# A change to a kernel

A Trainium2 kernel in raw Bass. Each change is traced through the code before it is run; then its result is given, and at the end why.

## The inputs

From the reference program:

~~~python
D_MODEL = 1024
BATCH = 1
SEQ = 256
DEPTH = 2
GRID_W = 64
CTX_LEN = 256
N_MIXERS = 2
RET_HEADS = 4
RET_QK_DIM = D_MODEL // RET_HEADS
RET_V_DIM = 2 * D_MODEL // RET_HEADS
RET_CHUNK = 128
NAT_HEAD_DIM = 32
NAT_HEADS = D_MODEL // NAT_HEAD_DIM
NAT_WIN_ROWS = 8
NAT_WIN_COLS = 16
MLP_HIDDEN = 4 * D_MODEL
ROPE_BASE = 10000.0
LN_EPS = 1e-5
DN_ALPHA = (2.0 * DEPTH) ** 0.25
DN_BETA = (8.0 * DEPTH) ** -0.25
N_RET_LAYERS = (DEPTH + 1) // 2
N_NAT_LAYERS = DEPTH // 2
PLE_DIM = 256
D_FF = 2752
M_HEADS = 4
M_HEAD_DIM = 256
M_WIDTH = M_HEADS * M_HEAD_DIM
M_CHUNK = 64
CONV_K = 4
A_Q_HEADS = 16
A_KV_HEADS = 4
A_HEAD_DIM = 64
A_GROUP = A_Q_HEADS // A_KV_HEADS
A_WIDTH = A_Q_HEADS * A_HEAD_DIM
A_KV_WIDTH = A_KV_HEADS * A_HEAD_DIM
WINDOW = 128
A_BLOCK = 128
EPS = 1e-6
N_IN = 4 * M_WIDTH + 2 * M_HEADS + A_WIDTH + 2 * A_KV_WIDTH + 2 * D_MODEL
_drawn_inputs = setup_inputs
def setup_inputs(seed=0):
    out = dict(first_inputs(seed))
    for name, value in second_inputs(seed + 1).items():
        if name != "x":
            out[name + "_2"] = value
    return out
def setup_inputs(seed=0):
    import zlib
    import numpy as np
    out = dict(_drawn_inputs(seed))
    spreads = {}
    factors = {'ada_b': 3.061,
     'nat_rpb': 8.0,
     'ffn1_norm_2': 3.969,
     'mix_norm_2': 3.4,
     'm_conv_b_2': 52.312,
     'm_igate_b_2': 200.0,
     'm_out_norm_2': 5.407,
     'a_q_norm_2': 8.0,
     'a_k_norm_2': 8.0,
     'a_sinks_2': 39.318,
     'ffn2_norm_2': 4.056,
     'ple_norm_2': 36.355}
    for name, (base, spread) in spreads.items():
        noise = np.random.default_rng([zlib.crc32(name.encode()), seed]).standard_normal(out[name].shape)
        drawn = base * np.exp(spread * noise) if base else spread * noise
        out[name] = jnp.asarray(drawn.astype(out[name].dtype))
    for name, factor in factors.items():
        out[name] = (out[name] * factor).astype(out[name].dtype)
    return out
~~~

## The kernel

This version passes the check below. Parts that the changes do not touch are left out, as marked.

~~~python
from contextlib import ExitStack
import numpy as np
import concourse.bass as bass
from concourse import mybir
F32 = mybir.dt.float32
F32R = mybir.dt.float32r
ALU = mybir.AluOpType
ACT = mybir.ActivationFunctionType
AX = mybir.AxisListType.X
P = 128
D = 1024
KT = D // P
T = 256
TT = T // P
BANK = 512
# ... lines 16 to 31 left out
MLP_CHUNKS = 4
# ... lines 33 to 35 left out
MH = 4
# ... lines 37 to 39 left out
AHD = 64
CONV_K = 4
BIG = -1e30
RING = 3
N_LAYER_DMAS = 14
BLOCK = 2048
O_QK, O_V, O_O, O_I, O_AQ, O_AK, O_GM, O_GA = 0, 2048, 3072, 4096, 4104, 5128, 5640, 6664
C_ID, C_ROPE, C_WIN, C_PAIR, C_HEAD, C_ABS, C_REL, C_MF, C_MB, C_TRI = 0, 128, 264, 328, 330, 334, 718, 1102, 1486, 1870
# ... lines 48 to 56 left out
def constants():
# ... lines 58 to 70 left out
    c[0:4, C_PAIR:C_PAIR + 2] = np.tile(np.eye(2), (2, 1))
# ... lines 72 to 83 left out
    def __init__(self, sem, name, loop, unit=1):
        self.sem, self.name, self.loop, self.unit = sem, name, loop, unit
        self.sent = self.taken = 0
    def up(self):
        self.sent += self.unit
        return self.unit
    def at(self, value):
        assert value > 0, self.name
        i, step = self.loop.get("i"), PER_LAYER.get(self.name, 0)
        return value if i is None or not step else i * step + value
    def now(self):
        return self.at(self.sent)
    def next(self, n=1):
        self.taken += n * self.unit
        return self.at(self.taken)
def build(nc, a, out, upto=99, counts=None):
    loop = {}
    with ExitStack() as ctx:
        def sb(name, shape, dt=F32):
            return ctx.enter_context(nc.sbuf_tensor(name, shape, dt))
        signals = {}
        def signal(name, unit=1):
            signals[name] = Signal(ctx.enter_context(nc.semaphore(name)), name, loop, unit)
            return signals[name]
        psum = ctx.enter_context(nc.psum_tensor("psum", [P, 8, BANK], F32))
        raw = sb("raw", [P, RING, BLOCK])
        wgt_hi = sb("wgt_hi", [P, RING, BLOCK], F32R)
        wgt_lo = sb("wgt_lo", [P, RING, BLOCK], F32R)
        X = sb("X", [P, 4, D])
        xh = sb("xh", [P, KT, 2 * T], F32R)
        xl = sb("xl", [P, KT, 2 * T], F32R)
        yh = sb("yh", [P, 4096], F32R)
        yl = sb("yl", [P, 4096], F32R)
        W = sb("W", [P, 13200])
# ... lines 118 to 133 stand in the diff
        act_part = signal("act_part")
        dve_part = signal("dve_part")
        act_own = signal("act_own")
        dve_own = signal("dve_own")
        pool_own = signal("pool_own")
        high_done = signal("high_done")
        split_done = signal("split_done")
        x_ready = signal("x_ready")
# ... lines 142 to 154 left out
        raw_in = [signal(f"raw_in{s}", 16) for s in range(RING)]
# ... lines 156 to 166 left out
        units = {}
        blocks, split_blocks = [], []
# ... lines 169 to 171 left out
        def open_unit(pe, key, owner):
            b = min((k for k in range(8) if not bank["last"][k] or "full" in units[bank["last"][k]]),
                    key=lambda k: units[bank["last"][k]]["full"] if bank["last"][k] else 0)
            if bank["last"][b]:
                last = units[bank["last"][b]]
                pe.wait_ge(freed[last["owner"]].sem, freed[last["owner"]].at(last["freed"]))
            assert key not in units, key
            units[key] = {"bank": b, "owner": owner}
            bank["last"][b] = key
            return psum[:, b, :]
        def close_unit(key, ins):
            u = units[key]
            owned[u["owner"]] += 1
            u["freed"] = owned[u["owner"]]
            ins.then_inc(psum_full.sem, psum_full.up())
            u["full"] = psum_full.sent
            u["need"] = len(split_blocks)
        def out_of(key):
            return freed[units[key]["owner"]].sem
        def emptied(key):
            return freed[units[key]["owner"]].at(units[key]["freed"])
        def filled(key):
            return psum_full.at(units[key]["full"])
# ... lines 195 to 209 stand in the diff
            split_blocks[s]["release"] = (weights_used, weights_used.sent) if key is None else (psum_full, units[key]["full"])
        def wblock(w, k0, kn, c0, cn):
            return lambda i: w[k0 * P:(k0 + kn) * P, c0:c0 + cn].rearrange("(k p) n -> p k n", p=P)
        def lblock(w, k0, kn, c0, cn):
            return lambda i: w[i][k0 * P:(k0 + kn) * P, c0:c0 + cn].rearrange("(k p) n -> p k n", p=P)
        def view(lo, a_, b_):
            return W[:, lo:lo + a_ * b_].rearrange("p (a b) -> p a b", a=a_)
        gate_b, ln_gb = view(0, 2, D), view(2048, 2, D)
        r_tab, r_strip = view(2048, 4, 384), view(3584, 2, 384)
# ... lines 219 to 225 stand in the diff
        n_prob, n_probT = view(10240, N_BUFS, 512), X[:, 2:4, :].rearrange("p a (b n) -> p (a b) n", n=512)
        nat_steps = [(qt, h) for h in range(NAT_HEADS) for qt in range(TT)]
        tri = W[:, 0:384]
        l_rows, sink, gbias = W[:, 12976:13104], W[:, 13104:13120], W[:, 13120:13128]
# ... lines 230 to 258 left out
        block = ctx.enter_context(nc.Block())
        start = {}
        @block.tensor
        def _(pe):
            def mm(o, l, r, start_, stop):
                return pe.matmul(o, l, r, start=start_, stop=stop, skip_group_check=True)
# ... lines 265 to 268 left out
            def transposes(key, owner, tiles):
                o = open_unit(pe, key, owner)
                at = 0
                for t in tiles:
                    n, m = t.shape
                    ins = pe.transpose(o[0:m, at:at + n], t, ident[0:n, 0:n])
                    at += n
                close_unit(key, ins)
            def tokens_by_features(name, kts, col0, ncols, tts, oh, ol, owner, mkblock, split_k=None, after=None, ready=None):
                split_k = split_k or [(k, min(4, kts - k)) for k in range(0, kts, 4)]
                for c in range(ncols // BANK):
                    outs = {}
                    for k0, kn_ in split_k:
                        wh, wl, n = take_block(pe, mkblock(k0, kn_, col0 + c * BANK, BANK))
# ... lines 283 to 299 left out
            def features_by_tokens(name, col0, ntiles, n_tok, owner, mkblock, base=0, after=None, ready=None):
                for g in range(ntiles // 2):
                    wh, wl, n = take_block(pe, mkblock(0, KT, col0 + g * 2 * P, 2 * P))
                    for j in range(2):
                        key = (name, base + 2 * g + j)
                        o = open_unit(pe, key, owner)
                        for kt in range(KT):
                            if ready and g == j == 0:
                                pe.wait_ge(out_of(ready(kt)), emptied(ready(kt)))
                            ins = mm3(o[:, 0:n_tok], wh[:, kt, j * P:(j + 1) * P], wl[:, kt, j * P:(j + 1) * P],
                                      xh[:, kt, 0:n_tok], xl[:, kt, 0:n_tok], kt == 0, kt == KT - 1)
                        close_unit(key, ins)
# ... lines 312 to 346 stand in the diff
                        o = open_unit(pe, key, "act")
                        for j in range(4):
                            col = mod[:, layer, part, 4 * c + j, s:s + 1]
# ... lines 350 to 356 left out
                return lambda kt: (name, kt // per)
# ... lines 358 to 398 stand in the diff
                    n = T if s < 2 else 2 * T
                    o = open_unit(pe, ("rs", h, s), "dve")
# ... lines 401 to 408 stand in the diff
                    if tt < 2:
                        pairs = [(s, rs[:, s, tt * P:(tt + 1) * P]) for s in range(4)]
                    else:
                        pairs = [(s, rs[:, s + 2, (tt - 2) * P:(tt - 1) * P]) for s in (2, 3)]
# ... lines 413 to 418 stand in the diff
                pe.wait_ge(out_of(("ro", h, 3)), emptied(("ro", h, 3)))
# ... lines 420 to 425 left out
            pe.wait_ge(x_ready.sem, x_ready.next(4))
            mlp(0, range(4), features_of("h0m", X, range(4)))
# ... lines 428 to 437 stand in the diff
                if qt == 0:
                    pe.wait_ge(q_ready.sem, q_ready.next())
                o = open_unit(pe, ("ns", n), "act")
# ... lines 441 to 488 left out
            def feed_forward(n, ready):
                gate, up, down = (a[f"ffn{n}_w_{x}_2"] for x in ("gate", "up", "down"))
                for g in range(FF_GROUPS):
                    cn, at = (2 * P, P) if g < FF_GROUPS - 1 else (D_FF - 2 * P * g, P // 2)
                    outs = {}
                    for half, w in ((0, gate), (1, up)):
                        wh, wl, s = take_block(pe, lblock(w, 0, KT, g * 2 * P, cn))
# ... lines 496 to 511 left out
                def rows(k0, kn_, c0, cn):
# ... lines 513 to 518 left out
            def hybrid_layer():
# ... lines 520 to 523 left out
                wb = lambda *k: lblock(w, *k)
                ready = normed("mx")
                for g in range(8):
                    wh, wl, s = take_block(pe, wb(0, KT, O_QK + g * 2 * P, 2 * P))
# ... lines 528 to 536 left out
                wh, wl, s = take_block(pe, wb(0, KT, O_I, 2 * MH))
# ... lines 538 to 651 left out
                wh, wl, s = take_block(pe, lblock(a["ple_proj_w_2"], 0, 2, 0, D))
# ... lines 653 to 660 left out
            with pe.Fori(0, DEPTH) as i:
                loop["i"] = i
                pe.wait_ge(act_out.sem, act_out.at(owned["act"]))
                pe.wait_ge(dve_out.sem, dve_out.at(owned["dve"]))
# ... lines 665 to 669 left out
        def _(act):
            def act_(o, i, f=ACT.Copy, **k):
                return nc.scalar.activation(o, i, f, **k)
            def operand(key, dst, affine=()):
                act.wait_ge(psum_full.sem, filled(key))
                o = bank_of(key)
                for n, (c, sc, sh) in enumerate(affine):
                    ins = act_(o[:, c[0]:c[1]], o[:, c[0]:c[1]], ACT.Identity, scale=sc, bias=sh)
                if affine:
                    ins.then_inc(act_own.sem, act_own.up())
# ... lines 680 to 686 stand in the diff
                    if streams == 2:
                        operand((name, kt), xh[:, kt, :],
                                [((s * T, (s + 1) * T), m(1, s), m(0, s)) for s in range(2)])
                    elif kt % 2:
                        k0 = kt - 1
# ... lines 692 to 706 stand in the diff
                for s in range(streams):
                    for c in range(2):
                        act.wait_ge(psum_full.sem, filled(("gate", layer, part, s, c)))
                        o = bank_of(("gate", layer, part, s, c))
                        act_(gate_b[:, s, c * BANK:(c + 1) * BANK], o).then_inc(act_out.sem, act_out.up())
# ... lines 712 to 720 stand in the diff
                    act_(o, o, ACT.Relu).then_inc(act_own.sem, act_own.up())
                    act.wait_ge(act_own.sem, act_own.now())
                    act_(o, o, ACT.Square).then_inc(act_own.sem, act_own.up())
# ... lines 724 to 731 stand in the diff
                    src = a["nat_rpb"][0, h]
                    src = bass.AP(src.tensor, src.offset + (5 - rr) * NAT_BIAS_COLS + 15 - (GRID_W - 1),
                                  [[1, GRID_W], [NAT_BIAS_COLS, 6], [1, GRID_W]])
                    act.dma_start(dst, src).then_inc(bias_in[h % 2].sem, bias_in[h % 2].up())
            for r, x, n in ((0, a["c"], 8), (8, a["c_ctx"].unsqueeze(0), 8), (16, a["ada_b"][0:1], 48), (64, a["ada_b"][1:2], 48)):
                act.dma_start(W[r:r + n, 0:P], x.rearrange("a (r n) -> (a r) n", n=P)).then_inc(rows_in.sem, rows_in.up())
            act.dma_start(cst[:, :], a["consts"][:, 0:C_ABS]).then_inc(const_in.sem, const_in.up())
            act.dma_start(small[:, 0:8], a["ret_decay"].rearrange("a b h -> a (b h)").to_broadcast([P, 8])).then_inc(decay_in.sem, decay_in.up())
            act.dma_start(X[:, 0:TT, :], a["x"][0].rearrange("(t p) n -> p t n", p=P)).then_inc(x_in.sem, x_in.up())
            act.dma_start(X[:, TT:2 * TT, :], a["ctx"][0].rearrange("(t p) n -> p t n", p=P)).then_inc(x_in.sem, x_in.up())
# ... lines 742 to 753 stand in the diff
                    act.wait_ge(dve_part.sem, dve_part.next())
# ... lines 755 to 761 left out
                act_(r_exp[:, 3, :], r_tab[:, 1, :], ACT.Exp, scale=b_pos, bias=b256).then_inc(act_part.sem, act_part.up())
                for name, dst in (("rq", rq), ("rk", rk)):
                    for d in range(2):
# ... lines 765 to 768 left out
                        if prev in units:
                            act.wait_ge(out_of(prev), emptied(prev))
                        sw = r_swap[:, d, :]
# ... lines 772 to 782 stand in the diff
                if h == 0:
# ... lines 784 to 792 left out
            for t in range(KT):
                act.wait_ge(psum_full.sem, filled(("nq", t)))
                act_(rows_of(nq[:, t, :]), turned(bank_of(("nq", t))[:, 0:T]), scale=NAT_HD ** -0.5).then_inc(act_out.sem, act_out.up())
# ... lines 796 to 808 stand in the diff
                    qt, h = nat_steps[n]
                    c = 32 * qt + h
                    act.wait_ge(dve_part.sem, dve_part.next())
                    if n >= N_BUFS:
                        act.wait_ge(psum_full.sem, psum_full.at(units[("nt", n - N_BUFS)]["full"]))
                    o = psum[:, units[("ns", n)]["bank"], :]
                    act_(n_prob[:, n % N_BUFS, :], o, ACT.Exp, bias=small[:, 192 + c:193 + c],
                                      accum_out=small[:, 256 + c:257 + c]).then_inc(act_out.sem, act_out.up())
# ... lines 817 to 819 left out
                if 0 <= m < n_steps:
# ... lines 821 to 824 left out
                    act_(n_probT[:, m % N_BUFS, :], bank_of(("nt", m))).then_inc(act_out.sem, act_out.up())
                m = n - N_LAG
                if m >= 0 and m % 8 == 7:
                    kt = m // 8
                    act.wait_ge(psum_full.sem, filled(("no", kt)))
                    act_(rows_of(yh[:, kt * T:(kt + 1) * T]), turned(bank_of(("no", kt))[:, 0:T])).then_inc(act_part.sem, act_part.up())
# ... lines 831 to 858 left out
            def hybrid_layer():
# ... lines 860 to 934 left out
                for n in range(len(a_groups) + LAG):
# ... lines 936 to 940 left out
                            act.wait_ge(psum_full.sem, psum_full.at(units[("at", n - A_BUFS)]["full"]))
# ... lines 942 to 950 left out
                    if m >= 0 and units[("at", m)]["owner"] == "act":
                        act.wait_ge(psum_full.sem, filled(("at", m)))
# ... lines 953 to 955 left out
                        act_(a_buf(a_probT, m), bank_of(("at", m))).then_inc(act_out.sem, act_out.up())
# ... lines 957 to 964 left out
                for c in range(2):
                    for tt in range(TT):
                        act.wait_ge(psum_full.sem, filled(("pg", c, tt)))
                        act_(sig_g[:, tt, c * BANK:(c + 1) * BANK], bank_of(("pg", c, tt)), ACT.Sigmoid).then_inc(act_out.sem, act_out.up())
# ... lines 969 to 975 left out
        def _(dve):
            v = nc.vector
            split = {"next": 0, "limit": start["split"]}
            def keep_up(key, ahead=2):
                u = units[key]
                while split["next"] < min(u["need"] + ahead, split["limit"]):
                    s = split["next"]
                    b = split_blocks[s]["block"]
                    split["next"] += 1
                    size = b["size"]
                    dve.wait_ge(raw_in[b["slot"]].sem, raw_in[b["slot"]].at(b["landed"]))
                    if s - RING >= split["base"]:
                        sig, val = split_blocks[s - RING]["release"]
                        dve.wait_ge(sig.sem, sig.at(val))
                    r = raw[:, b["slot"], :size]
                    v.tensor_copy(wgt_hi[:, s % RING, :size], r).then_inc(high_done.sem, high_done.up())
                    dve.wait_ge(high_done.sem, high_done.now())
                    v.tensor_tensor(wgt_lo[:, s % RING, :size], r, wgt_hi[:, s % RING, :size], ALU.subtract).then_inc(split_done.sem, split_done.up())
            split["base"] = 0
            def low(key, dst_lo, dst_hi, ahead=2):
# ... lines 996 to 998 left out
                dve.wait_ge(act_part.sem, act_part.next())
                n = int(np.prod(dst_lo.shape[1:]))
                v.tensor_tensor(dst_lo, like(o[:, 0:n], dst_lo), dst_hi, ALU.subtract).then_inc(dve_out.sem, dve_out.up())
            def like(o, dst):
                return o if len(dst.shape) == 2 else o.rearrange("p (a b) -> p a b", a=dst.shape[1])
            def low_scaled(key, cols, lo, hi):
# ... lines 1005 to 1007 left out
                dve.wait_ge(act_part.sem, act_part.next())
# ... lines 1009 to 1011 left out
                ins.then_inc(dve_out.sem, dve_out.up())
            def low_x(name, tts):
                for u in range(KT // (4 // len(tts))):
                    if len(tts) == 4:
# ... lines 1016 to 1030 stand in the diff
                ins.then_inc(dve_own.sem, dve_own.up())
                dve.wait_ge(dve_own.sem, dve_own.now())
            def add_gated(key, tt, c, gate, ahead=2):
# ... lines 1034 to 1038 left out
                v.tensor_tensor(o, o, gate_b[:, s, c * BANK:(c + 1) * BANK], ALU.mult).then_inc(dve_own.sem, dve_own.up())
                dve.wait_ge(dve_own.sem, dve_own.now())
                x = X[:, tt, c * BANK:(c + 1) * BANK]
                v.tensor_tensor(x, o, x, ALU.add).then_inc(dve_out.sem, dve_out.up())
            def add_and_norm(tts, key, gate):
                stats = small[:, 32:32 + 12 * len(tts)].rearrange("p (t s) -> p t s", t=len(tts))
                for c in range(2):
                    for tt in tts:
                        add_gated(key(c, tt), tt, c, gate, 2 - 2 * c)
                        x, st, mv = X[:, tt, :], stats[:, tt, :], small[:, 80 + 2 * tt:82 + 2 * tt]
                        dve.wait_ge(dve_out.sem, dve_out.now())
                        v.bn_stats(st[:, 6 * c:6 * c + 6], X[:, tt, c * BANK:(c + 1) * BANK]).then_inc(dve_own.sem, dve_own.up())
# ... lines 1051 to 1055 left out
                        v.tensor_scalar(small[:, 88 + tt:89 + tt], mv[:, 1:2], LN_EPS, None, ALU.add).then_inc(var_ready.sem, var_ready.up())
                        if tt == tts[0]:
                            dve.wait_ge(ln_in.sem, ln_in.next(2))
                        v.scalar_tensor_tensor(out=x, in0=x, scalar=mv[:, 0:1], in1=ln_gb[:, 0, :],
                                               op0=ALU.subtract, op1=ALU.mult).then_inc(dve_own.sem, dve_own.up())
                        dve.wait_ge(dve_own.sem, dve_own.now())
                        dve.wait_ge(rstd_dve.sem, rstd_dve.next())
                        v.scalar_tensor_tensor(out=x, in0=x, scalar=small[:, 92 + tt:93 + tt], in1=ln_gb[:, 1, :],
                                               op0=ALU.mult, op1=ALU.add).then_inc(x_ready.sem, x_ready.up())
            def mlp(layer, tts):
                n = len(tts) * P
                for c in range(MLP_CHUNKS):
# ... lines 1068 to 1070 left out
                    if c == MLP_CHUNKS - 1:
                        add_and_norm(tts, lambda g, tt: (("down", layer, c), g, tt), gate)
                    else:
# ... lines 1074 to 1081 stand in the diff
            dve.wait_ge(act_part.sem, act_part.next())
            v.tensor_copy(vt[:, 0:112], o[:, 0:112]).then_inc(dve_out.sem, dve_out.up())
            dve.wait_ge(dve_out.sem, dve_out.now())
# ... lines 1085 to 1095 stand in the diff
            for h in range(RET_HEADS):
                dve.wait_ge(act_part.sem, act_part.next())
                v.tensor_tensor(r_exp[:, 0, :], r_exp[:, 0, :], r_tab[:, 2, :], ALU.mult)
                v.tensor_tensor(r_exp[:, 1, :], r_exp[:, 1, :], r_tab[:, 3, :], ALU.mult)
                v.tensor_tensor(r_exp[:, 2, :], r_exp[:, 2, :], r_exp[:, 3, :], ALU.add).then_inc(dve_own.sem, dve_own.up())
# ... lines 1101 to 1104 left out
                for name, dst in (("rq", rq), ("rk", rk)):
                    for d in range(2):
# ... lines 1107 to 1109 left out
                        dve.wait_ge(act_part.sem, act_part.next())
# ... lines 1111 to 1121 left out
                        v.tensor_tensor(lat, lat, sw, ALU.add).then_inc(dve_out.sem, dve_out.up())
                for s in range(4):
# ... lines 1124 to 1128 left out
                    strip = r_strip[:, 0 if s < 2 else 1, lo:lo + T]
                    ins = v.tensor_tensor(rs[:, s, :], o[:, 0:T], strip, ALU.mult)
# ... lines 1131 to 1137 stand in the diff
                    dve.wait_ge(psum_full.sem, filled(("ro", h, tt)))
                    o = bank_of(("ro", h, tt))
# ... lines 1140 to 1143 left out
                    ins = v.bn_aggr(mv[:, 2 * tt:2 * tt + 2], st[:, 6 * tt:6 * tt + 6])
# ... lines 1145 to 1150 stand in the diff
                    ins = v.tensor_scalar(o, o, mv[:, 2 * tt:2 * tt + 1], small[:, 92 + tt:93 + tt], ALU.subtract, ALU.mult)
# ... lines 1152 to 1154 left out
                for tt in range(4):
                    dve.wait_ge(out_of((("rg", h), 0, tt)), emptied((("rg", h), 0, tt)))
                    o = psum[:, units[("ro", h, tt)]["bank"], :]
                    v.tensor_tensor(rg[:, tt, :], o, rg[:, tt, :], ALU.mult).then_inc(dve_out.sem, dve_out.up())
# ... lines 1159 to 1170 left out
            v.memset(small[:, 321:322], 0.0).then_inc(tab_free.sem, tab_free.up())
# ... lines 1172 to 1179 stand in the diff
                if this:
                    qt, h = nat_steps[n]
                    keep_up(("ns", n))
# ... lines 1183 to 1188 left out
                    v.tensor_tensor(rows4(o[:, 0:T]), rows4(o[:, 0:T]), b, ALU.add).then_inc(dve_own.sem, dve_own.up())
# ... lines 1190 to 1264 left out
            def hybrid_layer():
# ... lines 1266 to 1369 left out
                for name in (("aq", 0), ("aq", 1), ("ak", 0)):
                    for tt in range(TT):
# ... lines 1372 to 1383 left out
                        if name[0] == "aq":
                            dst = qn[:, tt, name[1] * BANK:(name[1] + 1) * BANK].rearrange("p (h d) -> p h d", d=AHD)
                            v.tensor_tensor(dst, x, r, ALU.mult).then_inc(dve_out.sem, dve_out.up())
                        else:
                            dst = kn[:, tt, :].rearrange("p (h b d) -> p h b d", b=2, d=AHD)
# ... lines 1389 to 1392 left out
                for n in range(len(a_groups) + N_LAG):
# ... lines 1394 to 1414 left out
                        dve.wait_ge(psum_full.sem, filled(("at", m)))
# ... lines 1416 to 1418 left out
                        v.tensor_copy(a_buf(a_probT, m), bank_of(("at", m))).then_inc(dve_out.sem, dve_out.up())
                    done = n - N_LAG
                    if done >= 0:
# ... lines 1422 to 1424 left out
                        if m % per == per - 1:
# ... lines 1426 to 1436 left out
                            dst = U[:, qt, u * BANK:(u + 1) * BANK].rearrange("p (h d) -> p h d", h=8)
# ... lines 1438 to 1477 left out
        def _(pool):
# ... lines 1479 to 1489 left out
            def load_vectors(layer):
                rows = [(V_FFN1, "ffn1_norm_2"), (V_MIX, "mix_norm_2"), (V_CW, "m_conv_w_2"), (V_CB, "m_conv_b_2"),
# ... lines 1492 to 1546 left out
        def _(sp):
            def load(n):
                b = blocks[n]
                if n >= RING:
# ... lines 1551 to 1557 stand in the diff
            if upto >= 1:
                assert all(blocks[start["blocks"] - 1 - k]["release"][0] is split_done for k in range(RING))
# ... lines 1560 to 1565 left out
                sp.wait_ge(dve_out.sem, end)
                sp.wait_ge(lay_in.sem, 16 * N_LAYER_DMAS * (1 + DEPTH))
            else:
                sp.wait_ge(x_ready.sem, x_ready.sent)
# ... lines 1570 to 1592 left out
~~~

## The check

Each version is built for the chip and then run in the instruction-level simulator with its race detector on. The run must end, and the outputs must be finite and agree with the reference within bounds. A version can fail by a data race, a semaphore race, a deadlock, NaN or inf, wrong values, a read of memory that it has not written, or a refusal by the build. The simulator fills memory that was never written with NaN and refuses most reads of bytes that still belong to an earlier tile. The race detector takes semaphore waits and drains, with what follows from them, as order. Queue order serves between TensorE's matmuls and transposes, except in the row-tile case below; on another engine it does not order a compute instruction's write after an earlier compute instruction's read, whatever the distance. It also counts as data races, when nothing orders them, two engines on one PSUM bank and 32-partition quadrant, reads included; two matmuls from different row tiles of one tiling mode into one bank and quadrant; and two Pool instructions in which different Q7 cores both read or both write the same 16 partitions, the cores being counted from each operand's start partition. A wait on an engine's compute instruction covers its earlier compute instructions. Most reads of SBUF or PSUM bytes last written under another tensor's name are refused, padding included.

## Change 1, to the kernel above

~~~diff
--- before.py
+++ after.py
@@ -118,16 +118,13 @@
         cst = sb("cst", [P, C_ABS])
         vt = sb("vt", [P, P])
         mod = sb("mod", [P, DEPTH, 6, KT, 2])
-        silc = sb("silc", [P, KT, 2])
-        sil4 = sb("sil4", [P, KT, 4], F32R)
+        silc = sb("silc", [P, 48])
         small = sb("small", [P, 352])
         yh_pad, yl_pad = xh[0:P // 2, 5, T:2 * T], xl[0:P // 2, 5, T:2 * T]
         ident = cst[:, C_ID:C_ID + P]
-        pair_sum = cst[0:4, C_PAIR:C_PAIR + 2]
         U = X[:, 2:4, :]
         psum_full = signal("psum_full")
         weights_used = signal("weights_used")
-        rows_used = signal("rows_used")
         values_done = signal("values_done")
         act_out = signal("act_out")
         dve_out = signal("dve_out")
@@ -195,15 +192,23 @@
         def bank_of(key):
             return psum[:, units[key]["bank"], :]
         def take_block(pe, source):
+            s, block = len(split_blocks), fetch(source)
+            block["release"] = (split_done, s + 1)
+            split_blocks.append({"block": block, "release": None})
+            view = lambda t: t[:, s % RING, :block["size"]].rearrange("p (a b) -> p a b", a=block["shape"][1])
+            pe.wait_ge(split_done.sem, split_done.at(s + 1))
+            return view(wgt_hi), view(wgt_lo), s
+        def fetch(source):
             n, shape = len(blocks), source(0).shape
             slot = n % RING
             raw_in[slot].sent += 16
-            blocks.append({"index": n, "source": source, "shape": shape, "size": shape[1] * shape[2], "slot": slot,
-                           "landed": raw_in[slot].sent, "release": (split_done, n + 1)})
-            split_blocks.append({"block": blocks[n], "release": None})
-            view = lambda t: t[:, slot, :blocks[n]["size"]].rearrange("p (a b) -> p a b", a=shape[1])
-            pe.wait_ge(split_done.sem, split_done.at(n + 1))
-            return view(wgt_hi), view(wgt_lo), n
+            blocks.append({"index": n, "source": source, "shape": shape, "size": int(np.prod(shape[1:])), "slot": slot,
+                           "landed": raw_in[slot].sent, "release": None})
+            return blocks[n]
+        def take_raw(pe, source):
+            block = fetch(source)
+            pe.wait_ge(raw_in[block["slot"]].sem, raw_in[block["slot"]].at(block["landed"]))
+            return raw[:, block["slot"], :block["size"]], block
         def release(s, ins=None, key=None):
             if key is None:
                 ins.then_inc(weights_used.sem, weights_used.up())
@@ -219,7 +224,9 @@
         rq, rk = view(4352, 2, 2 * T), view(5376, 2, 2 * T)
         rv, rg, rs = view(6400, 4, RET_V), view(8448, 4, RET_V), view(10496, 6, T)
         r_exp, r_swap = view(10496, 4, 384), view(12032, 2, T)
-        mod_rows = [W[0:4, 12544:12544 + BANK], W[0:4, 10240:10240 + BANK]]
+        mod_rows = [W[:, 12544:12544 + BANK], W[:, 10240:10240 + BANK]]
+        ada_pair = (1, 2, 2, None)
+        ada_at = ([(0, 1), (2, 3), (4, 5), (6, 7)], [(0,), (1,), (2,), (3,)], [(4,), (5,), (6,), (7,)], [()] * 4)
         nq, nk, nv = view(0, KT, T), view(2048, KT, 2 * T), view(6144, 4, D)
         n_bias = view(12288, 2, 384)
         n_q = view(11776, 2, T)
@@ -312,35 +319,25 @@
                     release(n, key=key)
                     if after:
                         after(g)
-            def modulation(layer, part, n):
-                c, half = n // 2, n % 2
-                wh, wl, s = take_block(pe, wblock(a["ada_w"][layer], 4 * half, 4, part * D + c * BANK, BANK))
-                key = ("modr", layer, part, c)
-                o = open_unit(pe, key, "act") if half == 0 else bank_of(key)
-                for k in range(4):
-                    kt = 4 * half + k
-                    mm(o[0:4, :], sil4[:, kt, :], wh[:, k, :], kt == 0, False)
-                    ins = mm(o[0:4, :], sil4[:, kt, :], wl[:, k, :], False, kt == KT - 1)
-                if half == 0:
-                    release(s, ins)
+            def modulation(layer, pair, kt):
+                r, block = take_raw(pe, lambda i: a["ada_w"][layer][kt * P:(kt + 1) * P, pair * 2 * D:(pair + 1) * 2 * D])
+                key = ("ada", layer, pair)
+                o = open_unit(pe, key, "act") if kt == 0 else bank_of(key)
+                streams = silc[:, 2 * kt:2 * kt + 32]
+                for j in range(4):
+                    ins = mm(o[32 * j:32 * j + 32, :], streams, r[:, j * BANK:(j + 1) * BANK], kt == 0, kt == KT - 1)
+                if kt < KT - 1:
+                    ins.then_inc(weights_used.sem, weights_used.up())
+                    block["release"] = (weights_used, weights_used.sent)
                 else:
                     close_unit(key, ins)
-                    release(s, key=key)
-                if n == 2:
-                    modulation_columns(layer, part, 0)
-            def modulation_columns(layer, part, c=1):
-                row, key = ("modr", layer, part, c), ("mod", layer, part)
-                pe.wait_ge(out_of(row), emptied(row))
-                o = open_unit(pe, key, "dve") if c == 0 else bank_of(key)
-                for j in range(4):
-                    kt = 4 * c + j
-                    ins = mm(o[:, 2 * kt:2 * kt + 2], mod_rows[layer][:, j * P:(j + 1) * P], pair_sum, True, True)
-                if c == 0:
-                    ins.then_inc(rows_used.sem, rows_used.up())
-                else:
-                    close_unit(key, ins)
+                    block["release"] = (psum_full, units[key]["full"])
+            def modulation_columns(layer, pair):
+                rows = ("ada", layer, pair)
+                pe.wait_ge(out_of(rows), emptied(rows))
+                transposes(("mod", layer, pair), "dve", [mod_rows[layer][:, m * P:(m + 1) * P] for m in range(4)])
             def gates(layer, part, streams):
-                pe.wait_ge(out_of(("mod", layer, part)), emptied(("mod", layer, part)))
+                pe.wait_ge(out_of(("mod", layer, part // 2)), emptied(("mod", layer, part // 2)))
                 for s in range(streams):
                     for c in range(2):
                         key = ("gate", layer, part, s, c)
@@ -358,41 +355,40 @@
             def mlp(layer, tts, ready):
                 n_tok = len(tts) * P
                 for c in range(MLP_CHUNKS):
-                    in_up = {1: 0, 3: 1} if layer == 0 else {}
-                    in_down = {0: 2, 1: 3} if layer == 0 else {}
+                    k0 = 4 * (c % 2)
+                    in_up = {1: k0, 3: k0 + 1} if layer == 0 else {}
+                    in_down = {0: k0 + 2, 1: k0 + 3} if layer == 0 else {}
                     features_by_tokens(("up", layer), c * D, KT, n_tok, "dve",
                                        lambda *k: wblock(a["mlp_w1"][layer], *k), base=c * KT,
-                                       after=lambda b: b in in_up and modulation(1, c, in_up[b]),
+                                       after=lambda b: b in in_up and modulation(1, c // 2, in_up[b]),
                                        ready=ready if c == 0 else None)
                     tokens_by_features(("down", layer, c), KT, 0, D, tts, hid(yh, n_tok), hid(yl, n_tok), "dve",
                                        lambda k0, kn_, c0, cn: wblock(a["mlp_w2"][layer], c * KT + k0, kn_, c0, cn),
-                                       after=lambda b: b in in_down and modulation(1, c, in_down[b]),
+                                       after=lambda b: b in in_down and modulation(1, c // 2, in_down[b]),
                                        ready=lambda kt: (("up", layer), c * KT + kt))
-                    if layer == 0:
-                        modulation_columns(1, c)
+                    if layer == 0 and c % 2:
+                        modulation_columns(1, c // 2)
             pe.wait_ge(const_in.sem, const_in.at(16))
             pe.wait_ge(rows_in.sem, rows_in.at(16 * 4))
             transposes(("vec",), "dve", [W[0:112, 0:P]])
             pe.wait_ge(act_part.sem, act_part.at(1))
             pe.wait_ge(out_of(("vec",)), emptied(("vec",)))
-            pe.wait_ge(x_ready.sem, x_ready.next())
-            for n in range(4):
-                modulation(0, 0, n)
-            for n in range(4):
-                modulation(0, 1, n)
-                if n == 0:
-                    modulation_columns(0, 0)
-            modulation_columns(0, 1)
+            for kt in range(KT):
+                modulation(0, 0, kt)
+            modulation_columns(0, 0)
             pe.wait_ge(x_in.sem, x_in.at(32))
             ready = features_of("h0", X, range(4))
             wb = lambda *k: wblock(a["ret_w_in"][0], *k)
             for h in range(RET_HEADS):
                 features_by_tokens(("rq", h), h * T, 2, 2 * T, "dve", wb, ready=ready if h == 0 else None)
-                modulation(0, 2 + h, 0)
+                for kt in ada_at[h][0]:
+                    modulation(0, ada_pair[h], kt)
                 features_by_tokens(("rk", h), D + h * T, 2, 2 * T, "dve", wb)
-                modulation(0, 2 + h, 1)
+                for kt in ada_at[h][1]:
+                    modulation(0, ada_pair[h], kt)
                 tokens_by_features(("rv", h), KT, 2 * D + h * RET_V, RET_V, range(4), x_op(xh), x_op(xl), "act", wb)
-                modulation(0, 2 + h, 2)
+                for kt in ada_at[h][2]:
+                    modulation(0, ada_pair[h], kt)
                 pe.wait_ge(out_of((("rk", h), 1)), emptied((("rk", h), 1)))
                 pe.wait_ge(out_of((("rv", h), 0, 3)), emptied((("rv", h), 0, 3)))
                 for s in range(4):
@@ -401,8 +397,8 @@
                     for d in range(2):
                         ins = mm(o[:, 0:n], rk[:, d, s * P:(s + 1) * P], rq[:, d, 0:n], d == 0, d == 1)
                     close_unit(("rs", h, s), ins)
-                modulation(0, 2 + h, 3)
-                modulation_columns(0, 2 + h)
+                for kt in ada_at[h][3]:
+                    modulation(0, ada_pair[h], kt)
                 pe.wait_ge(out_of(("rs", h, 3)), emptied(("rs", h, 3)))
                 for tt in range(4):
                     o = open_unit(pe, ("ro", h, tt), "dve")
@@ -413,6 +409,8 @@
                     for n, (s, l) in enumerate(pairs):
                         ins = mm(o, l, rv[:, s, :], n == 0, n == len(pairs) - 1)
                     close_unit(("ro", h, tt), ins)
+                if h in (0, 2):
+                    modulation_columns(0, ada_pair[h])
                 tokens_by_features(("rg", h), KT, 4 * D + h * RET_V, RET_V, range(4), x_op(xh), x_op(xl), "act", wb)
                 if h == 0:
                     gates(0, 2, 2)
@@ -428,10 +426,10 @@
             pe.wait_ge(x_ready.sem, x_ready.next(4))
             wb = lambda *k: wblock(a["nat_w_in"][0], *k)
             features_by_tokens("nq", 0, KT, T, "act", wb, ready=features_of("h1", X, range(4)))
-            features_by_tokens("nk", D, KT, 2 * T, "act", wb, after=lambda b: modulation(1, 4, b))
+            features_by_tokens("nk", D, KT, 2 * T, "act", wb, after=lambda b: modulation(1, 2, b))
             tokens_by_features("nv", KT, 2 * D, D, range(4), x_op(xh), x_op(xl), "act", wb,
-                               after=lambda b: (modulation(1, 5, b), b == 0 and modulation_columns(1, 4)))
-            modulation_columns(1, 5)
+                               after=lambda b: modulation(1, 2, 4 + b))
+            modulation_columns(1, 2)
             pe.wait_ge(out_of(("nv", 1, 3)), emptied(("nv", 1, 3)))
             def nat_scores(n):
                 qt, h = nat_steps[n]
@@ -680,7 +678,7 @@
                     act.wait_ge(act_own.sem, act_own.now())
                 act_(dst, o[:, 0:int(np.prod(dst.shape[1:]))]).then_inc(act_part.sem, act_part.up())
             def operand_x(name, layer, part, streams):
-                dve_owner = ("mod", layer, part + 1)
+                dve_owner = ("mod", layer, (part + 1) // 2)
                 act.wait_ge(out_of(dve_owner), emptied(dve_owner))
                 for kt in range(KT):
                     m = lambda j, s: mod[:, layer, part + j, kt, s:s + 1]
@@ -692,15 +690,12 @@
                         operand((name, kt // 2), xh[:, k0:k0 + 2, 0:T],
                                 [((j * T, (j + 1) * T), mod[:, layer, part + 1, k0 + j, 0:1],
                                   mod[:, layer, part, k0 + j, 0:1]) for j in range(2)])
-            def mod_row(layer, part, c):
-                act.wait_ge(psum_full.sem, filled(("modr", layer, part, c)))
-                before = ("mod", *divmod(6 * layer + part - 1, 6))
-                if c == 1:
-                    act.wait_ge(rows_used.sem, rows_used.next())
-                elif before in units:
+            def mod_row(layer, pair):
+                act.wait_ge(psum_full.sem, filled(("ada", layer, pair)))
+                before = ("mod", *divmod(3 * layer + pair - 1, 3))
+                if before in units:
                     act.wait_ge(psum_full.sem, filled(before))
-                o = bank_of(("modr", layer, part, c))
-                act_(mod_rows[layer], o[0:4, :]).then_inc(act_out.sem, act_out.up())
+                act_(mod_rows[layer], bank_of(("ada", layer, pair))).then_inc(act_out.sem, act_out.up())
             def gates(layer, part, streams, used=None):
                 if used:
                     act.wait_ge(out_of(used), emptied(used))
@@ -712,9 +707,8 @@
             def mlp(layer, tts):
                 n = len(tts) * P
                 for t in range(MLP_CHUNKS * KT):
-                    if layer == 0 and t and t % KT == 0:
-                        mod_row(1, t // KT - 1, 0)
-                        mod_row(1, t // KT - 1, 1)
+                    if layer == 0 and t == 2 * KT:
+                        mod_row(1, 0)
                     kt = t % KT
                     act.wait_ge(psum_full.sem, filled((("up", layer), t)))
                     o = bank_of((("up", layer), t))[:, 0:n]
@@ -724,8 +718,7 @@
                     act.wait_ge(act_own.sem, act_own.now())
                     act_(yh[:, kt * n:(kt + 1) * n], o).then_inc(act_part.sem, act_part.up())
                 if layer == 0:
-                    mod_row(1, MLP_CHUNKS - 1, 0)
-                    mod_row(1, MLP_CHUNKS - 1, 1)
+                    mod_row(1, 1)
             def load_bias(h):
                 for rr in range(2):
                     dst = n_bias[rr * GRID_W:(rr + 1) * GRID_W, h % 2, :].rearrange("p (e k) -> p e k", k=GRID_W)
@@ -742,12 +735,10 @@
             act.dma_start(r_tab, a["consts"][:, C_ABS:C_ABS + 1536].rearrange("p (a b) -> p a b", a=4)).then_inc(tab_in.sem, tab_in.up())
             act.wait_ge(psum_full.sem, filled(("vec",)))
             o = bank_of(("vec",))
-            act_(silc[:, :, :], o[:, 0:16].rearrange("p (s k) -> p k s", s=2), ACT.Silu).then_inc(act_part.sem, act_part.up())
+            act_(silc[:, 0:2 * KT].rearrange("p (k s) -> p k s", s=2), o[:, 0:16].rearrange("p (s k) -> p k s", s=2), ACT.Silu).then_inc(act_part.sem, act_part.up())
             act.wait_ge(decay_in.sem, decay_in.at(16))
             act_(small[:, 8:16], small[:, 0:8], ACT.Exp).then_inc(act_part.sem, act_part.up())
-            for part in range(2):
-                for c in range(2):
-                    mod_row(0, part, c)
+            mod_row(0, 0)
             operand_x("h0", 0, 0, 2)
             for h in range(RET_HEADS):
                 if h == 0:
@@ -772,11 +763,11 @@
                         act_(sw[0:64, :], o[64:128, 0:T])
                         act_(sw[64:128, :], o[0:64, 0:T])
                         act_(dst[:, d, T:2 * T], o[:, T:2 * T]).then_inc(act_part.sem, act_part.up())
-                mod_row(0, 2 + h, 0)
                 for tt in range(4):
                     act.wait_ge(psum_full.sem, filled((("rv", h), 0, tt)))
                     act_(rv[:, tt, :], bank_of((("rv", h), 0, tt))).then_inc(act_out.sem, act_out.up())
-                mod_row(0, 2 + h, 1)
+                if h in (0, 2):
+                    mod_row(0, ada_pair[h])
                 for tt in range(4):
                     act.wait_ge(psum_full.sem, filled((("rg", h), 0, tt)))
                     act_(rg[:, tt, :], bank_of((("rg", h), 0, tt)), ACT.Silu).then_inc(act_out.sem, act_out.up())
@@ -796,13 +787,11 @@
             for t in range(KT):
                 act.wait_ge(psum_full.sem, filled(("nk", t)))
                 act_(nk[:, t, :], bank_of(("nk", t))).then_inc(act_out.sem, act_out.up())
-                if t % 4 == 3:
-                    mod_row(1, 4, t // 4)
             for c in range(2):
                 for tt in range(4):
                     act.wait_ge(psum_full.sem, filled(("nv", c, tt)))
                     act_(nv[:, tt, c * BANK:(c + 1) * BANK], bank_of(("nv", c, tt))).then_inc(act_out.sem, act_out.up())
-                mod_row(1, 5, c)
+            mod_row(1, 2)
             n_steps = len(nat_steps)
             for n in range(n_steps + N_LAG):
                 if n < n_steps:
@@ -1016,15 +1005,18 @@
                         low((name, u), xl[:, u, :], xh[:, u, :], 1)
                     else:
                         low((name, u), xl[:, 2 * u:2 * u + 2, 0:T], xh[:, 2 * u:2 * u + 2, 0:T], 1)
-            def modulation(layer, part):
-                keep_up(("mod", layer, part), 1)
-                dve.wait_ge(psum_full.sem, filled(("mod", layer, part)))
-                o = bank_of(("mod", layer, part))
-                c = 16 + 48 * layer + 8 * part
-                bias = vt[:, c:c + 8].unsqueeze(2).to_broadcast([P, KT, 2])
-                v.scalar_tensor_tensor(
-                    out=mod[:, layer, part], in0=o[:, 0:16].rearrange("p (k s) -> p k s", s=2),
-                    scalar=1.0 if part in (1, 4) else 0.0, in1=bias, op0=ALU.add, op1=ALU.add).then_inc(dve_out.sem, dve_out.up())
+            def modulation(layer, pair):
+                keep_up(("mod", layer, pair), 1)
+                dve.wait_ge(psum_full.sem, filled(("mod", layer, pair)))
+                o = bank_of(("mod", layer, pair)).rearrange("p (m j r) -> p j m r", m=4, j=4)
+                for q in range(2):
+                    part = 2 * pair + q
+                    c = 16 + 48 * layer + 8 * part
+                    bias = vt[:, c:c + 8].rearrange("p (j m) -> p j m", j=2).unsqueeze(3).to_broadcast([P, 2, 4, 2])
+                    ins = v.scalar_tensor_tensor(
+                        out=mod[:, layer, part].rearrange("p (j m) s -> p j m s", j=2), in0=o[:, 2 * q:2 * q + 2, :, 0:2],
+                        scalar=1.0 if part in (1, 4) else 0.0, in1=bias, op0=ALU.add, op1=ALU.add)
+                ins.then_inc(dve_out.sem, dve_out.up())
             def prescale(tts):
                 for tt in tts:
                     ins = v.tensor_scalar(X[:, tt, :], X[:, tt, :], ALPHA, None, ALU.mult)
@@ -1074,8 +1066,9 @@
                         for g in range(2):
                             for tt in tts:
                                 add_gated((("down", layer, c), g, tt), tt, g, gate)
-                    if layer == 0:
-                        modulation(1, c)
+                    if layer == 0 and c % 2:
+                        modulation(1, c // 2)
+            v.memset(silc[:, 2 * KT:48], 0.0)
             keep_up(("vec",))
             dve.wait_ge(psum_full.sem, filled(("vec",)))
             o = bank_of(("vec",))
@@ -1085,11 +1078,7 @@
             dve.wait_ge(act_part.sem, act_part.next())
             v.tensor_scalar(small[:, 16:24], small[:, 8:16], -1.0, None, ALU.mult)
             v.tensor_scalar(small[:, 24:32], small[:, 8:16], -256.0, None, ALU.mult).then_inc(dve_part.sem, dve_part.up())
-            v.tensor_copy(sil4[:, :, 0:2], silc[:, :, :]).then_inc(dve_own.sem, dve_own.up())
-            dve.wait_ge(dve_own.sem, dve_own.now())
-            v.tensor_tensor(sil4[:, :, 2:4], silc[:, :, :], sil4[:, :, 0:2], ALU.subtract).then_inc(x_ready.sem, x_ready.up())
             modulation(0, 0)
-            modulation(0, 1)
             low_x("h0", range(4))
             prescale(range(4))
             rows4 = lambda t: t.rearrange("p (a b) -> p a b", a=ROWS)
@@ -1131,7 +1120,6 @@
                     if s >= 2:
                         ins = v.tensor_tensor(rs[:, s + 2, :], o[:, T:2 * T], r_strip[:, 0, lo:lo + T], ALU.mult)
                     ins.then_inc(dve_out.sem, dve_out.up())
-                modulation(0, 2 + h)
                 st, mv = small[:, 32:56], small[:, 80:88]
                 for tt in range(4):
                     keep_up(("ro", h, tt))
@@ -1145,6 +1133,8 @@
                 ins.then_inc(dve_own.sem, dve_own.up())
                 dve.wait_ge(dve_own.sem, dve_own.now())
                 v.tensor_scalar(small[:, 88:92], mv.rearrange("p (t s) -> p t s", s=2)[:, :, 1], LN_EPS, None, ALU.add).then_inc(var_ready.sem, var_ready.up())
+                if h in (0, 2):
+                    modulation(0, ada_pair[h])
                 dve.wait_ge(rstd_dve.sem, rstd_dve.next())
                 for tt in range(4):
                     o = psum[:, units[("ro", h, tt)]["bank"], :]
@@ -1172,8 +1162,7 @@
             mlp(0, range(4))
             low_x("h1", range(4))
             prescale(range(2))
-            modulation(1, 4)
-            modulation(1, 5)
+            modulation(1, 2)
             n_steps = len(nat_steps)
             for n in range(n_steps + N_LAG + 1):
                 this, before = n < n_steps, 1 <= n <= n_steps
@@ -1551,7 +1540,9 @@
                     sig, val = blocks[n - RING]["release"]
                     sp.wait_ge(sig.sem, sig.at(val))
                 i = loop.get("i")
-                dst = raw[:, b["slot"], :b["size"]].rearrange("p (a b) -> p a b", a=b["shape"][1])
+                dst = raw[:, b["slot"], :b["size"]]
+                if len(b["shape"]) == 3:
+                    dst = dst.rearrange("p (a b) -> p a b", a=b["shape"][1])
                 sp.dma_start(dst, b["source"](0 if i is None else i)).then_inc(raw_in[b["slot"]].sem, 16)
             for n in range(start.get("blocks", len(blocks))):
                 load(n)
~~~

### Trace

**Step 1. The hunks in order.**
- Declarations: `silc` becomes [P, 48], F32; `sil4`, `pair_sum` and `rows_used` go.
- `take_block` is split into `fetch` and bookkeeping by `s`. The new `take_raw` hands PE the raw F32 slot after waiting on `raw_in`.
- `mod_rows` become [128, 512]; `ada_pair` and `ada_at` are new.
- PE `modulation(layer, pair, kt)`: four M=32 matmuls into one bank at partitions 32j. `modulation_columns`: four 128x128 transposes. `gates` uses `part // 2`.
- PE `mlp`, start-up, retention heads, and the nk/nv blocks: new positions of the raw blocks.
- ACT: `mod_row(layer, pair)` copies the full bank; `operand_x` waits on the pair; call sites move.
- DVE: `modulation` reads two parts of a pair; `memset` of `silc[:, 16:48]`; the `sil4` writes and their `x_ready` increment go.
- SP: `load` accepts two-dimensional blocks.

**Step 2. Space and shapes.** `silc` grows from 16 to 48 words per partition, +128 bytes. `sil4` held 8·4 words, -128 bytes. The net is zero. For kt = 0, 3, 7, `silc[:, 2*kt:2*kt+32]` covers 0:32, 6:38 and 14:46, all inside 48. An ada block is 128 rows by 2048 columns, which fills one slot of BLOCK = 2048.

**Step 3. Are all `silc` bytes written before PE reads them?** ACT writes 0:16 and increments `act_part`, on which PE waits at 1. DVE's memset of 16:48 precedes `v.tensor_copy(vt...)`, whose `dve_out` increment PE waits for through `emptied(("vec",))`. A wait on an engine's compute instruction covers its earlier compute instructions, so both column ranges are ordered.

**Step 4. Matmul layout.** Streams [128, 32] against r [128, 512] gives [32, 512] at partitions 32j. Four column tiles use four quadrants of one bank, and `kt == 0` starts each. The Trainium skill's PSUM page scopes a first matmul's clearing to the bank and the quadrants written, so tile j does not clear the others' bits. Rows 32j and 32j+1 carry the two streams; the other rows are finite leftovers.

**Step 5. Is the column mapping right?** After transpose m, column m·128 + 32j + r on partition p holds output column j·512 + m·128 + p of stream r. The DVE view `(m j r) -> p j m r` takes j = 2q, 2q+1 for part 2·pair+q, with kt = 4(j-2q)+m. That agrees with `mod[...].rearrange("p (j m) s -> p j m s", j=2)` and with the bias view. The values agree.

**Step 6. Which block indices does PE produce first?** PE traces `transposes(("vec",), ...)`, which takes no weight block, so `close_unit` sets `u["need"] = len(split_blocks) = 0`. Then `for kt in range(KT): modulation(0, 0, kt)` calls `take_raw` eight times, giving blocks 0 to 7 with no entry in `split_blocks`. The first `take_block` is that of `("rq", 0)`: s = 0, n = 8, slot 8 % 3 = 2. Slot 2 is filled by blocks 2, 5 and 8, so `landed` for block 8 is 48. The next is s = 1, n = 9, slot 0, landed 64.

**Step 7. What does DVE do first?** After the memset it runs `keep_up(("vec",))` with the default `ahead=2`. The loop bound is `min(0 + 2, split["limit"])`. The line that assigns `start["split"]` is left out; as the limit on splitting before the layer loop it has to cover the blocks of retention and both MLPs, so it exceeds 2. With s = 0 the first emitted instruction is `dve.wait_ge(raw_in[2].sem, 48)`, since `b = split_blocks[0]["block"]` is block 8. In the version before, split block 0 was block 0, which lands with no release wait.

**Step 8. Can block 8 land at that point?** SP's `load(8)` has n >= RING and waits on `blocks[5]["release"]`. Block 5 is ada kt = 5, released by `(weights_used, 6)`. Already `load(3)` needs `weights_used` at 1, from the last matmul of kt = 0. Only blocks 0, 1 and 2 land freely; `raw_in[2]` then stands at 16, short of 48.

**Step 9. Can PE release block 0?** PE must first pass `pe.wait_ge(out_of(("vec",)), emptied(("vec",)))`. The owner is "dve" and this is its first unit, so the wait is `dve_out >= 1`. The first increment of `dve_out` is on `v.tensor_copy(vt[:, 0:112], ...)`, which DVE emits after `keep_up(("vec",))`. `keep_up` itself increments only `high_done` and `split_done`, and the memset increments nothing.

**Step 10. The cycle.** DVE waits for `raw_in2` >= 48. SP holds that back until PE has incremented `weights_used`. PE waits for `dve_out` >= 1. DVE supplies that only after its own wait. Could ACT break it? ACT reads `("vec",)`, increments `act_part`, and touches neither `dve_out` nor `weights_used`. The hang holds on every schedule.

**Step 11. Remaining places.** `ada_at` gives pair 1 kt 0..7 in head 0, pair 2 kt 0..3 in head 1 and 4..7 in head 2; head 3 has none. In `mlp`, c = 0 takes kt 0..3 and c = 1 takes 4..7, then columns follow at odd c. The nk and nv callbacks give kt 0..3 and 4..7. `wgt_hi` is indexed by `s % RING` on both PE and DVE. The SP assertion looks at the last three blocks before the loop, which belong to layer 1's MLP, where no ada block is taken.

**Step 12. Forecast.** The arithmetic and layout look sound. The first fault is the start-up cycle among DVE, SP and PE, met before any modulation matmul and independent of timing. The run should stop as a deadlock.

Verdict before the run: it deadlocks (chance of passing: 4 in 100).

### Result

The version was refused by the build.

~~~text
AssertionError: scalar_tensor_tensor: in0 lowers to [[4096, 128], [32, 2], [128, 4], [1, 2]], which has 3 free dimensions of more than one element; the compiler back end takes at most two besides the partition dimension (contiguous dimensions merge: slice or rearrange the operand so that they do, or issue one scalar_tensor_tensor per outer index) (the compiler back end: "ScalarTensorTensor instruction requires 2D or 3D inputs")
  line 1581, in kernel: build(nc, args, out)
  line 964, in build: @block.vector
  line 1081, in _: modulation(0, 0)
  line 1016, in modulation: ins = v.scalar_tensor_tensor(
~~~

## Trying a fix

The refusal concerns in0. A bank row is 512 words; `(m j r) -> p j m r`, then two j and `0:2`, gives [32, 2], [128, 4], [1, 2]: three free dimensions that cannot merge, where two are allowed. The new DVE `modulation` set it off. One instruction per j supplies two. Three hangs or miscounts lie behind it. Steps 7 to 10 give `keep_up(("vec",))`. In head 0 PE closes ro before mod while DVE signals mod first, so `emptied` of ro comes early, and mod, four ro and four rg want nine banks. In head 1 the open ada unit likewise makes nine, since ro is freed only after rg. Columns are to precede ro on both engines, and pair 2 is to open and close in head 1.

~~~diff
--- before.py
+++ after.py
@@ -227,5 +227,5 @@
         mod_rows = [W[:, 12544:12544 + BANK], W[:, 10240:10240 + BANK]]
         ada_pair = (1, 2, 2, None)
-        ada_at = ([(0, 1), (2, 3), (4, 5), (6, 7)], [(0,), (1,), (2,), (3,)], [(4,), (5,), (6,), (7,)], [()] * 4)
+        ada_at = ([(0, 1), (2, 3), (4, 5), (6, 7)], [(0, 1), (2, 3), (4, 5), (6, 7)], [()] * 4, [()] * 4)
         nq, nk, nv = view(0, KT, T), view(2048, KT, 2 * T), view(6144, 4, D)
         n_bias = view(12288, 2, 384)
@@ -400,4 +400,6 @@
                 for kt in ada_at[h][3]:
                     modulation(0, ada_pair[h], kt)
+                if h < 2:
+                    modulation_columns(0, ada_pair[h])
                 pe.wait_ge(out_of(("rs", h, 3)), emptied(("rs", h, 3)))
                 for tt in range(4):
@@ -410,6 +412,4 @@
                         ins = mm(o, l, rv[:, s, :], n == 0, n == len(pairs) - 1)
                     close_unit(("ro", h, tt), ins)
-                if h in (0, 2):
-                    modulation_columns(0, ada_pair[h])
                 tokens_by_features(("rg", h), KT, 4 * D + h * RET_V, RET_V, range(4), x_op(xh), x_op(xl), "act", wb)
                 if h == 0:
@@ -767,5 +767,5 @@
                     act.wait_ge(psum_full.sem, filled((("rv", h), 0, tt)))
                     act_(rv[:, tt, :], bank_of((("rv", h), 0, tt))).then_inc(act_out.sem, act_out.up())
-                if h in (0, 2):
+                if h < 2:
                     mod_row(0, ada_pair[h])
                 for tt in range(4):
@@ -1013,8 +1013,9 @@
                     part = 2 * pair + q
                     c = 16 + 48 * layer + 8 * part
-                    bias = vt[:, c:c + 8].rearrange("p (j m) -> p j m", j=2).unsqueeze(3).to_broadcast([P, 2, 4, 2])
-                    ins = v.scalar_tensor_tensor(
-                        out=mod[:, layer, part].rearrange("p (j m) s -> p j m s", j=2), in0=o[:, 2 * q:2 * q + 2, :, 0:2],
-                        scalar=1.0 if part in (1, 4) else 0.0, in1=bias, op0=ALU.add, op1=ALU.add)
+                    for j in range(2):
+                        bias = vt[:, c + 4 * j:c + 4 * j + 4].unsqueeze(2).to_broadcast([P, 4, 2])
+                        ins = v.scalar_tensor_tensor(
+                            out=mod[:, layer, part, 4 * j:4 * j + 4, :], in0=o[:, 2 * q + j, :, 0:2],
+                            scalar=1.0 if part in (1, 4) else 0.0, in1=bias, op0=ALU.add, op1=ALU.add)
                 ins.then_inc(dve_out.sem, dve_out.up())
             def prescale(tts):
@@ -1070,5 +1071,4 @@
                         modulation(1, c // 2)
             v.memset(silc[:, 2 * KT:48], 0.0)
-            keep_up(("vec",))
             dve.wait_ge(psum_full.sem, filled(("vec",)))
             o = bank_of(("vec",))
@@ -1121,4 +1121,6 @@
                         ins = v.tensor_tensor(rs[:, s + 2, :], o[:, T:2 * T], r_strip[:, 0, lo:lo + T], ALU.mult)
                     ins.then_inc(dve_out.sem, dve_out.up())
+                if h < 2:
+                    modulation(0, ada_pair[h])
                 st, mv = small[:, 32:56], small[:, 80:88]
                 for tt in range(4):
@@ -1134,6 +1136,4 @@
                 dve.wait_ge(dve_own.sem, dve_own.now())
                 v.tensor_scalar(small[:, 88:92], mv.rearrange("p (t s) -> p t s", s=2)[:, :, 1], LN_EPS, None, ALU.add).then_inc(var_ready.sem, var_ready.up())
-                if h in (0, 2):
-                    modulation(0, ada_pair[h])
                 dve.wait_ge(rstd_dve.sem, rstd_dve.next())
                 for tt in range(4):
~~~

Each `scalar_tensor_tensor` now has free shape 4 by 2, and one increment after all four covers a pair. `vec` no longer waits for block 8, which lands before `modulation(0, 0)` needs it. With mod ahead of ro, signals follow closing order, and ro with rg use exactly eight banks. New risk: heads 0 and 1 both put two ada blocks between the split blocks of rq, rk and rv, and four between those of rv and rg, so `keep_up` leans on PE running ahead. Left-out start and split limits remain unseen. Chance of passing: 72 in 100.

The patched version passed the check.

The run confirms the legal operand form and that the moved calls run together; no hunk was tested alone, nor on a chip. The patch cures the refusal. Of the "three hangs or miscounts", the `keep_up` cycle and the early `emptied` of ro follow from the printed lines; both counts of nine banks guess at left-out lines that open rg. "which lands before" is false: `modulation(0, 0)` still waits for block 8, now without a cycle. Given up: the early split at `vec` and spreading pair 2 over heads 1 and 2.

## Why change 1 failed

The deciding rule comes from the message: after contiguous dimensions merge, at most two free ones may stay longer than one element. Before the change DVE read `o[:, 0:16].rearrange("p (k s) -> p k s", s=2)`, whose elements are contiguous and merge into one run. The new view has the steps and counts [32, 2], [128, 4], [1, 2], and none of these three free dimensions merge; fixing j per instruction leaves two.

On a chip. The build refuses this version, so no program exists and nothing reaches a chip.

The trace in hindsight. What step 5 states about the mapping is true, but the step is incomplete. It closed with "The values agree" and never wrote `in0` as step and count pairs, so operand legality for this opcode was assumed. The steps and counts can be computed from the printed slice; the limit itself comes from the message.

The last sentence of step 6 is false. `("rq", 0)` takes one block, and `ada_at[0][0]` then takes ada blocks 9 and 10, so the split block s = 1 is n = 11 in slot 2, with `landed` 64. The cycle does not rest on it, because DVE already stops at s = 0.

The cycle of steps 6 to 10 follows from the printed lines, given a split limit above zero, which step 7 infers. It is likely a real second fault, but it was never run, because the refusal came first. The patched version does not have it: the call `keep_up(("vec",))` is gone, so `dve_out` rises without a weight block. Step 12 is where the forecast failed: it ranked this hang first and called the layout sound, although a refusal while building precedes any run.

To carry over. When a change gives a `scalar_tensor_tensor` a permuted or strided view, write each operand as step and count pairs, merge contiguous dimensions, and check that at most two free dimensions of more than one element remain, separately from checking that the values map correctly.
